# A change to a kernel

A Trainium2 kernel in raw Bass. Each change is traced through the code before it is run; then its result is given, and at the end why.

## The inputs

From the reference program:

~~~python
D_MODEL = 1024
BATCH = 1
SEQ = 256
DEPTH = 2
DEC_BATCH = 8
DEC_SEQ = 4
PAST_LEN = 1024
PAGE_SIZE = 128
HEAD_DIM = 64
H_FOX = 4
H_DIL = 4
H_DELTA = 8
W_FOX = H_FOX * HEAD_DIM
W_DIL = H_DIL * HEAD_DIM
W_DELTA = H_DELTA * HEAD_DIM
FOX_QBLK = 128
FOX_FORGET_BIAS = (2.0, 5.0, 8.0, 11.0)
DIL_PATTERNS = ((128, 1), (512, 4), (2048, 16))
DIL_WIN_MAX = 2048
DELTA_CHUNK = 64
CONV_W = 4
CONV_CH = 3 * W_DELTA
IN_SIZES = (3 * W_FOX, H_FOX, 3 * W_DIL, CONV_CH, H_DELTA, H_DELTA, W_DELTA)
IN_WIDTH = 3 * W_FOX + H_FOX + 3 * W_DIL + CONV_CH + 2 * H_DELTA + W_DELTA
PEER_HEADS = 8
PEER_NKEYS = 128
PEER_EXPERTS = PEER_NKEYS * PEER_NKEYS
PEER_QDIM = 256
PEER_HALF = PEER_QDIM // 2
PEER_TOPK = 16
PEER_TOK_BLK = 256
NORM_EPS = 1e-6
L2_EPS = 1e-6
NEG_INF = -1e30
kernel_name = 'hymba_fox_dilated_gdn_peer_step'
~~~

The reference program's inputs, by name, type and shape:

~~~text
x_prompt: float32 [1, 256, 1024]
x_sample: float32 [8, 4, 1024]
cache_fox_kv: float32 [2, 80, 128, 2, 4, 64]
cache_fox_logf: float32 [2, 80, 128, 4]
cache_dil_kv: float32 [2, 8, 1024, 2, 4, 64]
state_delta: float32 [2, 8, 8, 64, 64]
state_conv: float32 [2, 8, 3, 1536]
page_table: int32 [8, 8]
norm_mix: float32 [2, 1024]
w_in: float32 [2, 1024, 3604]
b_fox_f: float32 [2, 4]
conv_w: float32 [2, 4, 1536]
a_log: float32 [2, 8]
dt_bias: float32 [2, 8]
delta_norm: float32 [2, 64]
w_out: float32 [2, 1024, 1024]
norm_ffn: float32 [2, 1024]
peer_wq: float32 [2, 1024, 2048]
peer_keys: float32 [2, 8, 2, 128, 128]
peer_u: float32 [2, 16384, 1024]
peer_v: float32 [2, 16384, 1024]
norm_final: float32 [1024]
~~~

## The kernel

This version passes the check below. Parts that the changes do not touch are left out, as marked.

~~~python
from contextlib import ExitStack
import numpy as np
import concourse.bass as bass
from concourse import mybir
from concourse.alu_op_type import AluOpType as ALU
F32 = mybir.dt.float32
U32 = mybir.dt.uint32
I32 = mybir.dt.int32
ACT = mybir.ActivationFunctionType
AX = mybir.AxisListType
P = 128
D = 1024
DC = D // P
SEQ = 256
B = 8
T = 4
NS = B * T
# ... lines 18 to 21 left out
HD = 64
# ... lines 23 to 25 left out
NH = 8
# ... lines 27 to 33 left out
UNITS = [(0, h) for h in range(NH)] + [(1, h) for h in range(NH - 1)] + [(2, 0), (2, 1), (1, NH - 1)]
NU, NV, ND = 7, 7, 8
NUNITS = len(UNITS)
ROWS = NUNITS * TOPK
ADDED = [ROWS - TOPK + k for k in range(1, TOPK, 2)]
SUMMED = [i for i in range(ROWS) if i not in ADDED]
# ... lines 40 to 47 stand in the diff
        names += [f"q{g}"] + [f"k{g}.{p}" for p in range(4 * B + 2)] + [f"e{g}.{j}" for j in range(3)]
        names += [f"pt{g}", f"pt{g}_r"] + [f"v{g}.{p}" for p in range(2 * B)] + [f"b{g}.{j}" for j in range(3)]
# ... lines 50 to 56 stand in the diff
    rows |= {f"y{p}": 8 for p in range(8)} | {f"f{p}": 14 for p in range(8)}
    at, slots = 0, {}
    for name in names:
        slots[name] = at
        at += rows.get(name, 3)
    span, end = LAST_SLOT - FIRST_SLOT, slots[names[-1]]
    return {name: FIRST_SLOT + s * span // end for name, s in slots.items()}
SLOT = sample_stages()
# ... lines 65 to 74 left out
    while any(d is not None for d in due):
# ... lines 76 to 84 left out
def shape_constants():
    def dist_table(q, k):
        d = q[:, None] - k[None, :]
        ok = d >= 0
        cnt = ((d <= 128).astype(float) + ((d % 4 == 0) & (d <= 512)) + ((d % 16 == 0) & (d <= 2048))) * ok
        return d, cnt
    r = np.arange(P)
    keep, mix, smix = {}, {}, {}
    keep["ident"] = np.eye(P)
    keep["ones"] = np.ones((P, P))
    keep["iota16"] = np.tile(np.arange(16), (P, 1))
    keep["own_row"] = (r[:, None] % NS == np.arange(NS)[None, :]).astype(float)
    gt = (r[:, None] > r[None, :]).astype(float)
    mix["neg_le"] = -(r[:, None] <= r[None, :]).astype(float)
    mix["neg_one"] = -np.ones((P, P))
    same = r[:, None] // 64 == r[None, :] // 64
    mix["le64"] = ((r[:, None] <= r[None, :]) & same).astype(float)
    mix["gt64"] = ((r[:, None] > r[None, :]) & same).astype(float)
    i, j = r[:, None] % 64, np.arange(64)[None, :]
# ... lines 104 to 110 stand in the diff
    smix["lev1s"], smix["lev2s"] = mix["lev1"][:, 0:NS], mix["lev2"][:, 0:NS]
    smix["colb"] = np.tile((np.arange(NS)[None, :] // T == np.arange(B)[:, None]).reshape(1, -1).astype(float), (P, 1))
    mix["half"] = np.concatenate([np.tile((r < 64)[:, None], (1, 64)), np.tile((r >= 64)[:, None], (1, 64))], 1)
    dd, cc = [], []
    for qt in range(2):
        d, cnt = dist_table(128 * qt + r, np.arange(SEQ))
        dd.append(np.where(cnt > 0, d, 1e32))
        cc.append(cnt)
    mix["pdist"] = np.concatenate(dd, 1)
    mix["pcnt"] = np.concatenate(cc, 1)
    mix["causal"] = np.where(r[None, :] <= r[:, None], 0.0, NEG)
    rb, rh, rt = r // 16, (r % 16) // 4, r % 4
    kb, kt = np.arange(NS) // T, np.arange(NS) % T
    mine = (rb[:, None] == kb[None, :]) & (kt[None, :] <= rt[:, None])
    smix["smask"] = np.where(mine, 0.0, NEG)
    smix["neg_le4"] = np.zeros((P, NS))
    smix["neg_le4"][:NS] = -((kb[:, None] == kb[None, :]) & (kt[:, None] <= kt[None, :])).astype(float)
    pos = np.concatenate([(16 * np.arange(32)[:, None] + np.arange(4)[None, :]).ravel(), np.arange(512, PAST)])
# ... lines 129 to 138 left out
    for part in (keep, mix | smix):
        at = 0
# ... lines 141 to 145 left out
class Banks:
    def __init__(self, filled, drained, psum):
        self.filled, self.drained, self.psum = filled, drained, psum
        self.at, self.uses, self.where, self.among = 0, [0] * 8, {}, tuple(range(8))
    def plan(self, name, i, n=1, banks=None):
        got = []
        if banks is None:
            banks = [self.among[(self.at + m) % len(self.among)] for m in range(n)]
            self.at += n
        for b in banks:
            got.append((b, self.uses[b]))
            self.uses[b] += 1
        self.where[(name, i)] = got
    def ap(self, name, i=0, k=0):
        return self.psum[:, self.where[(name, i)][k][0], :]
    def full_sem(self, name, i=0, k=0):
        return self.filled[self.where[(name, i)][k][0]]
    def out_sem(self, name, i=0, k=0):
        return self.drained[self.where[(name, i)][k][0]]
    def wait_free(self, eng, l, name, i=0, k=0):
        b, o = self.where[(name, i)][k]
        if l * self.uses[b] + o > 0:
            eng.wait_ge(self.drained[b], l * self.uses[b] + o)
    def wait_full(self, eng, l, name, i=0, k=0):
        b, o = self.where[(name, i)][k]
        eng.wait_ge(self.filled[b], l * self.uses[b] + o + 1)
    def wait_out(self, eng, l, name, i=0, k=0):
        b, o = self.where[(name, i)][k]
        eng.wait_ge(self.drained[b], l * self.uses[b] + o + 1)
# ... lines 175 to 177 left out
    def by(self, ins):
        self.given += 1
        ins.then_inc(self.sem, self.step)
        return ins
    def wait(self, eng, l, k):
        eng.wait_ge(self.sem, l * (self.n * self.step) + k * self.step)
# ... lines 184 to 186 left out
    def by(self, ins):
        self.given += 1
        ins.then_inc(self.sem, 1)
# ... lines 190 to 192 left out
def build(nc, a, where):
    ctx = ExitStack()
    with ctx:
# ... lines 196 to 199 left out
        KEEPW, MIXW, SMIXW = a["c_keep"].shape[1], where["le4"][0], where["ones_gt"][0] - where["le4"][0]
# ... lines 201 to 204 left out
        ARENAW = 37376
        keep = sb("keep", [P, KEEPW])
# ... lines 207 to 209 left out
        arena = sb("arena", [P, ARENAW])
        psum = ctx.enter_context(nc.psum_tensor("psum", [P, 8, 512], F32))
# ... lines 212 to 222 left out
        ident, ones, iota16, own_row, rowb = (K(n) for n in ("ident", "ones", "iota16", "own_row", "rowb"))
# ... lines 224 to 232 left out
        S_AT, A_AT, W_AT, V_AT, C_AT, M_AT, L_AT = 0, 3328, 14336, 22528, 30720, 34816, 36864
# ... lines 234 to 251 left out
        def CS(name):
            o, w = where[name]
            return smix[:, o - MIXW:o - MIXW + w]
# ... lines 255 to 264 left out
        dl, db, de = Area(arena, A_AT, W_AT), Area(side, 0, SIDEW), Area(arena, C_AT + MIXW, M_AT)
        hTflat = hT[:, :, :].rearrange("p c n -> p (c n)")
        KEPT, WORK = ("attnT", "TT", "qeT", "nwT", "vb", "kd"), ("GG", "EX", "EXI", "LT", "kT", "qe", "kb", "kbe")
        per = [dict(zip(KEPT, [dl.take(512) for _ in KEPT])) for _ in range(2)]
        for t, area in ((0, dl), (1, db)):
            per[t].update(zip(WORK, [area.take(512) for _ in WORK]))
            per[t].update(kq=db.take(1024), T0=per[t]["qe"], P1=per[t]["kT"])
        decayed, st = db.take(256), db.take(256)
        vnw = [db.take(512), db.take(512)]
        otok = [db.take(512), db.take(512)]
        eglT = de.take(16)
        sd = Area(arena, A_AT, W_AT)
        s0 = sd.take(4096)
        nwm_at = sd.at
# ... lines 279 to 289 stand in the diff
        lfb = de.take(1024).rearrange("p (t h q) -> p t h q", t=2, h=4)
        ab = Area(hTflat, 0, DC * N)
        SMp = [ab.take(512).rearrange("p (a k) -> p a k", a=2) for _ in range(2)]
        PRp = [ab.take(512).rearrange("p (a k) -> p a k", a=2) for _ in range(2)]
        PTp = [area.take(512).rearrange("p (g a q) -> p g a q", g=2, a=2) for area in (dl, de)]
        at = Area(arena, 1280, W_AT)
        lfr = at.take(1024).rearrange("p (g r) -> p g r", g=PAGES)
        PTs = lfr
        ones_gt = arena[:, at.at:at.at + 1024]
        PRs = at.take(1056)
        SNs = at.take(32)
        at.take(256)
        NR = 3
        ring = [at.take(2048).rearrange("p (k c) -> p k c", c=256) for _ in range(NR)]
        kt_at = at.at
        KT = [at.take(2048).rearrange("p (g k) -> p g k", g=2) for _ in range(2)]
        gain_s, qTs = arena[:, kt_at:kt_at + D], arena[:, kt_at + D:kt_at + D + 16 * NS].rearrange(
# ... lines 307 to 310 left out
        QZ = hTflat[:, 256:2304].rearrange("p (g b r) -> p g b r", g=2, b=B)
# ... lines 312 to 346 left out
        bk = Banks(filled, drained, psum)
        sigs = {}
        def sig(name, n, step=1):
            sigs[name] = Signal(sem(name), n, step)
            return sigs[name]
# ... lines 352 to 378 left out
        conv_done = sig("conv_done", 3)
        silu_done = sig("silu_done", 3)
        tile_rows = sig("tile_rows", 3)
        gg_ready = sig("gg_ready", 3)
        lm_ready = [sig("lm_ready0", 6), sig("lm_ready1", 6), sig("lm_ready2", 2)]
# ... lines 384 to 390 stand in the diff
        gain_s_loaded = sig("gain_s_loaded", 1, 16)
        tile_summed = sig("tile_summed", 1)
        vnm_ready = sig("vnm_ready", 2)
        s0_loaded = sig("s0_loaded", 8, 16)
        states_ready = sig("states_ready", 2)
# ... lines 396 to 472 left out
        bk.among, bk.at = tuple(range(6)), 0
# ... lines 474 to 479 left out
        bk.among, bk.at = (6, 7), 0
# ... lines 481 to 485 left out
        bk.among, bk.at = tuple(range(8)), 0
# ... lines 487 to 503 left out
        GROUP_OF = [g for g, (i0, i1) in enumerate(QGROUPS) for _ in range(i0 // 2, i1 // 2)]
        LASTG = len(QGROUPS) - 1
        for g, (i0, i1) in enumerate(QGROUPS):
            if g:
                for i in range(i0, i1):
                    bk.plan("qf", i)
                for t in range(2):
# ... lines 511 to 516 stand in the diff
            bk.plan("st", 4 + h)
        bk.plan("oT", 2)
        bk.plan("lfT", 0)
        for g in range(2):
            bk.plan("SS", g, banks=(2, 3))
# ... lines 522 to 573 left out
        def ring_loads(eng, l):
            for i, key in enumerate(PIECES):
                ring_free(eng, l, i)
                dst, landed = ring[i % NR], ring_loaded[i % NR]
                if key[0] == 0:
                    _, kv, b = key
                    for pg in range(PAGES):
                        page = eng.value_load(ptab[0:1, b * PAGES + pg:b * PAGES + pg + 1], min_val=0,
                                              max_val=NPOOL - 1)
                        src = a["cache_fox_kv"].rearrange("l n s k h d -> (l n) s k (h d)")[
                            bass.ds(page + l * NPOOL, 1), :, kv, :].rearrange("o s c -> (o s) c")
                        eng.dma_start(dst[:, pg, :], src).then_inc(landed, 16)
                elif key[0] == 1:
                    _, kv, b = key
                    src = row0(l, a["cache_dil_kv"])[:, b, :, kv].rearrange("o s h d -> (o s) (h d)")
# ... lines 589 to 592 left out
                else:
                    src = row0(l, a["w_out" if key[0] == "wo" else "peer_wq"]).rearrange(
                        "o (c p) n -> (o p) c n", p=P)[:, :, 256 * key[1]:256 * key[1] + 256]
                    eng.dma_start(dst[:, 0:DC, :], src).then_inc(landed, 16)
# ... lines 597 to 601 left out
        def _(sp):
            def load_w(l, i):
                c0, w = CHUNKS[i]
                src = row0(l, a["w_in"]).rearrange("o (c p) n -> (o p) c n", p=P)[:, :, c0:c0 + w]
                sp.dma_start(wchunk(i), src).then_inc(w_loaded[i % 3], 16)
            sp.dma_start(keep[:, :], a["c_keep"]).then_inc(keep_loaded, 16)
            for t, (n0, r) in enumerate(TILES):
                src = a["x_prompt"][0, n0:n0 + r, :] if t < 2 else a["x_sample"].rearrange("b t d -> (b t) d")
                sp.dma_start(x[0:r, t, :], src).then_inc(x_loaded, 16)
# ... lines 611 to 673 left out
        def _(pool):
# ... lines 675 to 710 left out
            for l in range(DEPTH):
# ... lines 712 to 717 left out
                for t in range(3):
# ... lines 719 to 721 left out
                    for g, name in ((0, "fox_kv"), (1, "dil_kv")):
                        dst = row0(l, outs[name + ("_prompt" if t < 2 else "_sample")])\
# ... lines 724 to 748 left out
                pool.tensor_scalar(pidx[:, 0:1], pidx[:, 0:1], float(NPOOL), None, ALU.add).then_inc(pidx_moved, 1)
# ... lines 750 to 752 left out
            for t, (n0, r) in enumerate(TILES):
                dst = outs["y_prompt"][0, n0:n0 + r, :] if t < 2 else outs["y_sample"].rearrange("b t d -> (b t) d")
                pool.wait_ge(final_ready, t + 1)
                pool.dma_start(dst, arena[0:r, D * (t + 1):D * (t + 2)]).then_inc(y_stored, 16)
            pool.wait_ge(y_stored, 48)
        @block.tensor
        def _(pe):
            pe.wait_ge(keep_loaded, 16)
            def mm(out, lhsT, rhs, start=True, stop=True):
                return pe.matmul(out, lhsT, rhs, start=start, stop=stop)
            def transposes(l, name, i, k, pieces):
# ... lines 764 to 769 left out
                last.then_inc(bk.full_sem(name, i, k), 1)
# ... lines 771 to 776 left out
            def token_rows(l, name, t, chunk, c0, w):
# ... lines 778 to 782 left out
                last.then_inc(bk.full_sem(name, t), 1)
            def feature_rows(l, chunk, i0):
                w_wait(pe, l, chunk)
                for i in range(i0, i0 + 4):
# ... lines 787 to 791 left out
                    last.then_inc(bk.full_sem("pT", i), 1)
# ... lines 793 to 831 left out
            def each_block(l, name, i, parts):
# ... lines 833 to 838 left out
                last.then_inc(bk.full_sem(name, i), 1)
            def prompt_tile(l, t):
# ... lines 841 to 844 left out
                mm(bk.ap("gcs", t)[:, 8:16], C("gt64"), lgv[:, t, 4:12]).then_inc(bk.full_sem("gcs", t), 1)
# ... lines 846 to 848 left out
                mm(bk.ap("dec", t), C("gt64"), q["GG"]).then_inc(bk.full_sem("dec", t), 1)
# ... lines 850 to 855 left out
                for kind in range(3):
                    bk.wait_out(pe, l, "tr", (t, kind))
# ... lines 858 to 860 left out
                for k in range(4):
                    for c in range(2):
                        for p in range(2):
# ... lines 864 to 866 left out
                            if (k, c) == (3, 1):
                                last.then_inc(bk.full_sem("kk", t, p), 1)
# ... lines 869 to 886 left out
                for c in range(2):
                    bk.wait_free(pe, l, "wT", t, c)
                for h in range(NH):
                    for c in range(2):
# ... lines 891 to 893 left out
                        if h == NH - 1:
                            last.then_inc(bk.full_sem("wT", t, c), 1)
                each_block(l, "u", t, lambda rows, cols: (q["TT"][rows, cols], q["vb"][rows, cols]))
            def each_head(l, name, i, parts):
# ... lines 898 to 901 left out
                last.then_inc(bk.full_sem(name, i), 1)
            def sample_tile(l):
# ... lines 904 to 910 left out
                mm(bk.ap("gcs", t)[0:NS, 8:16], gt, lgv[0:NS, t, 4:12]).then_inc(bk.full_sem("gcs", t), 1)
# ... lines 912 to 920 left out
                for kind in range(3):
                    bk.wait_out(pe, l, "tr", (t, kind))
# ... lines 923 to 927 left out
                last.then_inc(bk.full_sem("kk", t), 1)
# ... lines 929 to 944 left out
            def delta_chunks(l):
                for c in range(4):
# ... lines 947 to 954 left out
                    for k in range(2):
                        bk.wait_out(pe, l, "wT", t, k)
                    bk.wait_out(pe, l, "tr", (t, 3))
                    for p in range(2):
                        bk.wait_free(pe, l, "vn", c, p)
                    for k in range(4):
                        for p in range(2):
# ... lines 962 to 965 left out
                            if k == 3:
                                last.then_inc(bk.full_sem("vn", c, p), 1)
                    for p in range(2):
                        bk.wait_free(pe, l, "oo", c, p)
# ... lines 970 to 979 left out
                    for p in range(2):
                        bk.wait_out(pe, l, "vn", c, p)
                    for h in range(NH):
                        last = mm(bk.ap("st", c)[64 * (h % 2):64 * (h % 2) + 64, (h // 2) * HD:(h // 2 + 1) * HD],
                                  q["kd"][rows, h * HD:(h + 1) * HD], vnw[t][rows, h * HD:(h + 1) * HD])
                    last.then_inc(bk.full_sem("st", c), 1)
                    yield chunk_time(c, 2)
                    query_state.wait(pe, l, 2 * c + 2)
                    for k in range(4):
                        for p in range(2):
                            cols = slice((2 * k + p) * HD, (2 * k + p + 1) * HD)
                            last = mm(bk.ap("oo", c, p)[rows, k * HD:(k + 1) * HD], q["attnT"][rows, cols],
                                      vnw[t][rows, cols], False, k == 3)
                            if k == 3:
                                last.then_inc(bk.full_sem("oo", c, p), 1)
            def output_norms(l):
                for t in range(2):
                    yield norm_time(t, 5)
                    onorm_ready.wait(pe, l, t + 1)
                    transposes(l, "oT", t, 0, [otok[t][:, k * P:(k + 1) * P] for k in range(4)])
# ... lines 1000 to 1027 stand in the diff
                    vnm_ready.wait(pe, l, h // 4 + 1)
                    bk.wait_free(pe, l, "st", 4 + h)
                    mm(bk.ap("st", 4 + h)[0:HD, :], q["kd"][0:NS, h * HD:(h + 1) * HD],
                       vnm[0:NS, (h % 4) * 512:(h % 4 + 1) * 512]).then_inc(bk.full_sem("st", 4 + h), 1)
                yield SLOT["oT"]
                onorm_ready.wait(pe, l, 3)
                transposes(l, "oT", 2, 0, [otok[2][0:NS, k * P:(k + 1) * P] for k in range(4)])
            def mixers(l):
# ... lines 1036 to 1042 left out
                last.then_inc(bk.full_sem("gl"), 1)
                gm_ready.wait(pe, l, 1)
                bk.wait_free(pe, l, "gls")
                mm(bk.ap("gls")[0:HD, 0:64], ones[0:NS, 0:HD], gm[0:NS, :]).then_inc(bk.full_sem("gls"), 1)
                merge(prompt_tile(l, 0), prompt_tile(l, 1), delta_chunks(l), output_norms(l), prompt_attention(l))
            def prompt_scores(l, u):
                g, hp, qt = u // 4, (u // 2) % 2, u % 2
                KW = P * (qt + 1)
                for ah in range(2):
# ... lines 1052 to 1061 left out
                    last.then_inc(bk.full_sem("S", (u, ah)), 1)
# ... lines 1063 to 1067 left out
            def prompt_outputs(l, u):
# ... lines 1069 to 1074 left out
                last.then_inc(bk.full_sem("O", u), 1)
# ... lines 1076 to 1095 left out
            def sample_attention(l, g):
                nk = PAGES if g == 0 else DILK
                widths = (512, 512) if g == 0 else (512, 128)
                def scores(p):
# ... lines 1100 to 1109 left out
                    if fin:
                        last.then_inc(bk.full_sem("SS", g, k), 1)
# ... lines 1112 to 1128 left out
                last.then_inc(bk.full_sem("SN", g), 1)
# ... lines 1130 to 1150 left out
                last.then_inc(bk.full_sem("OS", g), 1)
# ... lines 1152 to 1164 left out
            def sample_queries(l):
                for p in range(8):
# ... lines 1167 to 1177 left out
                    if p % 2:
                        last.then_inc(bk.full_sem("ys", i), 1)
# ... lines 1180 to 1182 left out
                for p in range(8):
# ... lines 1184 to 1193 left out
                    last.then_inc(bk.full_sem("qfs", p), 1)
# ... lines 1195 to 1201 left out
                last.then_inc(bk.full_sem("scs"), 1)
# ... lines 1203 to 1209 left out
            def out_half(l, t, hf):
# ... lines 1211 to 1216 left out
                last.then_inc(bk.full_sem("y", 2 * t + hf), 1)
            def scores(l, t, g):
# ... lines 1219 to 1223 left out
                last.then_inc(bk.full_sem("sc", (t, g)), 1)
            def first_queries(l, t):
# ... lines 1226 to 1228 left out
                for i in range(2):
# ... lines 1230 to 1235 left out
                    last.then_inc(bk.full_sem("qfirst", (t, i)), 1)
# ... lines 1237 to 1240 left out
            def retrieval(l):
# ... lines 1242 to 1250 left out
                for g, (i0, i1) in enumerate(QGROUPS):
                    if g == 0:
                        continue
                    for i in range(i0, i1):
# ... lines 1255 to 1260 left out
                        last.then_inc(bk.full_sem("qf", i), 1)
# ... lines 1262 to 1298 left out
        def _(act):
            def out_of(l, name, i, k, dst, src, func=ACT.Copy, scale=1.0):
                bk.wait_full(act, l, name, i, k)
                act.activation(dst, src, func, scale=scale).then_inc(bk.out_sem(name, i, k), 1)
# ... lines 1303 to 1305 left out
            def project(l):
# ... lines 1307 to 1313 left out
                last.then_inc(bk.out_sem("csT"), 1)
                for t, (n0, r) in enumerate(TILES):
                    bk.wait_full(act, l, "fv", t)
                    act.activation(kvr[t][0:r, 0, 256:512], bk.ap("fv", t)[0:r, 0:256], ACT.Copy)
                    act.activation(fraw[0:r, 4 * t:4 * t + 4], bk.ap("fv", t)[0:r, 256:260], ACT.Copy)\
                        .then_inc(bk.out_sem("fv", t), 1)
# ... lines 1320 to 1328 left out
                for i in range(8):
                    bk.wait_full(act, l, "pT", i)
                    scale = 0.125 if i % 4 < 2 else 1.0
                    act.activation(qkTp[:, i, :], bk.ap("pT", i)[:, 0:SEQ], ACT.Copy, scale=scale)
                    act.activation(qkTs[:, i, :], bk.ap("pT", i)[:, SEQ:N], ACT.Copy, scale=scale)\
                        .then_inc(bk.out_sem("pT", i), 1)
# ... lines 1335 to 1339 left out
                def conv_in(i0):
                    for i in range(i0, i0 + 4):
                        bk.wait_full(act, l, "pT", i)
                        act.activation(cT[:, i - 8, 3:3 + SEQ], bk.ap("pT", i)[:, 0:SEQ], ACT.Copy)
                        act.activation(seq[:, i - 8, :, 3:7], bk.ap("pT", i)[:, SEQ:N].rearrange(
                            "p (b s) -> p b s", b=B), ACT.Copy).then_inc(bk.out_sem("pT", i), 1)
# ... lines 1346 to 1364 left out
                for t, (n0, r) in enumerate(TILES):
                    out_of(l, "tk", (2, t), 0, tok[t][0:r, 2, :], bk.ap("tk", (2, t))[0:r, :])
            def prompt_tile(l, t):
                q = per[t]
                yield tile_time(t, 1)
                out_of(l, "gcs", t, 0, egv[:, t, :], bk.ap("gcs", t)[:, 0:16], ACT.Exp)
# ... lines 1371 to 1373 left out
                out_of(l, "dec", t, 0, q["EX"], bk.ap("dec", t), ACT.Exp)
                yield tile_time(t, 3)
                for kind, dst in enumerate((q["kT"], q["kq"][:, 0:512], q["kq"][:, 512:1024], q["qeT"])):
                    out_of(l, "tr", (t, kind), 0, dst, bk.ap("tr", (t, kind)))
                for n, s in enumerate(LEV[t]):
                    if n:
                        yield tile_time(t, 4 + 2 * n)
                        out_of(l, "p1", (t, s), 0, q["P1"], bk.ap("p1", (t, s)))
                yield tile_time(t, 16)
                for c in range(2):
# ... lines 1384 to 1389 stand in the diff
                ms_ready.wait(act, l, 9 + 1)
                root_ready.by(act.activation(qkss[0][0:NS, :], qkss[0][0:NS, :], ACT.Sqrt))
# ... lines 1392 to 1403 stand in the diff
                    yield chunk_time(c, 2)
                    by_pair = otok[t].rearrange("q (k p v) -> q p k v", p=2, v=HD)
                    for p in range(2):
                        out_of(l, "oo", c, p, by_pair[rows, p], bk.ap("oo", c, p)[rows, 0:256].rearrange(
                            "q (k v) -> q k v", v=HD))
            def output_norms(l):
                for t in range(2):
# ... lines 1411 to 1414 left out
                    out_of(l, "oT", t, 0, mixTp[:, 4:8, P * t:P * t + P],
                           bk.ap("oT", t).rearrange("p (c n) -> p c n", c=4))
            def mixers(l):
                out_of(l, "gl", 0, 0, eglT, bk.ap("gl")[:, 0:16], ACT.Exp)
                out_of(l, "gls", 0, 0, eglS[0:HD, :], bk.ap("gls")[0:HD, 0:64], ACT.Exp)
# ... lines 1420 to 1430 left out
            def prompt_attention(l):
                for u in range(8):
# ... lines 1433 to 1450 left out
                    last.then_inc(bk.out_sem("O", u), 1)
            def sample_attention(l, g):
                if g == 0:
# ... lines 1454 to 1459 left out
                    last.then_inc(bk.out_sem("lfT"), 1)
# ... lines 1461 to 1467 left out
                if g == 0:
                    for k in range(2):
                        bk.wait_full(act, l, "SS", 0, k)
                        act.activation(PRs[:, 512 * k:512 * k + 512], bk.ap("SS", 0, k), ACT.Exp, bias=mneg[:, 0:1],
                                       accum_out=den[:, k:k + 1]).then_inc(bk.out_sem("SS", 0, k), 1)
# ... lines 1473 to 1487 left out
                last.then_inc(bk.out_sem("OS", g), 1)
# ... lines 1489 to 1525 left out
            def expert_weights(l):
# ... lines 1527 to 1534 left out
                for n, (t, h) in enumerate(UNITS):
# ... lines 1536 to 1538 left out
                    for k in range(TOPK):
# ... lines 1540 to 1542 left out
                        if i in SUMMED:
# ... lines 1544 to 1547 left out
                            act.activation(diag[s % ND][:, 0:m], ident if t < 2 else own_row, ACT.Copy,
                                           scale=coefs[:, i:i + 1]).then_inc(diag_ready, 1)
# ... lines 1550 to 1564 left out
        def _(dve):
# ... lines 1566 to 1571 left out
            def tt(out, in0, in1, op):
                return v.tensor_tensor(out, in0, in1, op)
# ... lines 1574 to 1585 left out
            def mix_norm(l, between):
# ... lines 1587 to 1593 left out
                for t, (n0, r) in enumerate(TILES):
                    for hf in range(2):
                        bk.wait_full(dve, l, "xT_mix", 2 * t + hf)
                        tt(hT[:, 4 * hf:4 * hf + 4, n0:n0 + r],
                           bk.ap("xT_mix", 2 * t + hf)[:, 0:4 * r].rearrange("p (c n) -> p c n", c=4),
                           gain[:, 48 + 4 * hf:52 + 4 * hf][:, :, None].to_broadcast([P, 4, r]), ALU.mult)\
                            .then_inc(bk.out_sem("xT_mix", 2 * t + hf), 1)
            def ffn_norm(l, t):
                for hf in range(2):
                    part = x[:, t, 512 * hf:512 * hf + 512]
                    bk.wait_full(dve, l, "y", 2 * t + hf)
                    tt(part, part, bk.ap("y", 2 * t + hf), ALU.add).then_inc(bk.out_sem("y", 2 * t + hf), 1)
# ... lines 1606 to 1610 left out
                v.tensor_copy(hT[:, 0:4, P * t:P * t + P], bk.ap("xT_ffn", 2 * t).rearrange("p (c n) -> p c n", c=4))\
                    .then_inc(bk.out_sem("xT_ffn", 2 * t), 1)
# ... lines 1613 to 1626 left out
            def project(l):
                pad_zeroed.by(v.memset(cT[:, :, 0:3], 0.0))
                def gains():
                    bk.wait_full(dve, l, "vecT")
                    v.tensor_copy(gain[:, 0:56], bk.ap("vecT")[:, 0:56]).then_inc(bk.out_sem("vecT"), 1)
# ... lines 1632 to 1688 left out
            def prompt_tile(l, t):
# ... lines 1690 to 1704 left out
                for p in range(2):
# ... lines 1706 to 1708 left out
                    tt(by_pair(q["attnT"], p), pair[:, 1], by_pair(q["EXI"], p), ALU.mult)\
                        .then_inc(bk.out_sem("kk", t, p), 1)
                for p in range(2):
                    bk.wait_out(dve, l, "kk", t, p)
                T, TT = q["T0"], q["TT"]
# ... lines 1714 to 1721 left out
                bk.wait_full(dve, l, "tr", (t, 3))
                tt(heads(T), own("id_own"), heads(bk.ap("p1", (t, 1))), ALU.subtract)\
                    .then_inc(bk.out_sem("p1", (t, 1)), 1)
                bk.wait_out(dve, l, "p1", (t, 1))
                level_blocks(1)
                for n, s in enumerate(LEV[t]):
# ... lines 1728 to 1734 left out
                    if s != LEV[t][-1]:
# ... lines 1736 to 1738 left out
                        tt(T, T, bk.ap("dd", (t, s)), ALU.subtract).then_inc(bk.out_sem("dd", (t, s)), 1)
# ... lines 1740 to 1742 left out
                    tt(TT, TT, bk.ap("dt", (t, s)), ALU.subtract).then_inc(bk.out_sem("dt", (t, s)), 1)
            def sample_tile(l):
# ... lines 1745 to 1764 left out
                tt(heads(q["attnT"][0:r, 0:w], W), pair[:, 1], heads(q["EXI"][0:r, 0:w], W), ALU.mult)\
                    .then_inc(bk.out_sem("kk", t), 1)
                bk.wait_out(dve, l, "kk", t)
                T, TT = q["T0"][0:r, 0:w], q["TT"][0:r, 0:w]
# ... lines 1769 to 1777 left out
                tt(heads(T, W), idb, heads(bk.ap("p1", (t, 1))[0:r, 0:w], W), ALU.subtract)\
                    .then_inc(bk.out_sem("p1", (t, 1)), 1)
# ... lines 1780 to 1783 left out
                tt(TT, TT, bk.ap("dt", (t, 2))[0:r, 0:w], ALU.subtract).then_inc(bk.out_sem("dt", (t, 2)), 1)
            def output_norm(l, t, r):
                for c, k in (((2 * t, 0), (2 * t, 1), (2 * t + 1, 0), (2 * t + 1, 1)) if t < 2 else ((4, 0),)):
                    bk.wait_out(dve, l, "oo", c, k)
# ... lines 1788 to 1800 left out
            def delta_chunks(l):
                for c in range(4):
# ... lines 1803 to 1813 left out
                    for p in range(2):
                        bk.wait_full(dve, l, "vn", c, p)
                        tt(by_pair[0][rows, p], by_pair[1][rows, p],
                           bk.ap("vn", c, p)[rows, 0:256].rearrange("q (k v) -> q k v", v=HD), ALU.add)\
                            .then_inc(bk.out_sem("vn", c, p), 1)
# ... lines 1819 to 1821 left out
                    tt(st, decayed, bk.ap("st", c)[:, 0:256], ALU.add).then_inc(bk.out_sem("st", c), 1)
# ... lines 1823 to 1829 left out
            def mixers(l):
                state_zeroed.by(v.memset(st, 0.0))
                gates_ready.wait(dve, l, 1)
                gm_ready.by(tt(gm[0:NS, :].rearrange("p (b h) -> p b h", b=B),
                               rowb[0:NS, :][:, :, None].to_broadcast([NS, B, NH]),
                               lgv[0:NS, 2, 4:12][:, None, :].to_broadcast([NS, B, NH]), ALU.mult))
# ... lines 1836 to 1848 stand in the diff
                                  vnw[2][0:NS, (4 * hf + h) * HD:(4 * hf + h + 1) * HD][:, None, :]
# ... lines 1850 to 1866 stand in the diff
                vnm_ready.by(spread_values(0, 2))
                states = s0[0:HD, :].rearrange("p (g v) -> p g v", v=HD)
                for j in range(4):
                    yield SLOT[f"sc{j}"]
                    if j == 0:
                        bk.wait_full(dve, l, "oo", 4)
                        bk.wait_out(dve, l, "gls")
                        s0_loaded.wait(dve, l, 8)
                    dve_step.by(tt(states[:, 16 * j:16 * j + 16], states[:, 16 * j:16 * j + 16],
                                   eglS[0:HD, 16 * j:16 * j + 16][:, :, None].to_broadcast([HD, 16, HD]), ALU.mult))
                settle()
                for h in range(NH):
                    yield SLOT[f"ad{h}"]
                    bk.wait_full(dve, l, "st", 4 + h)
                    own = s0[0:HD, :].rearrange("p (b h v) -> p b h v", b=B, h=NH)[:, :, h, :]
                    tt(own, own, bk.ap("st", 4 + h)[0:HD, :].rearrange("p (b v) -> p b v", b=B), ALU.add)\
                        .then_inc(bk.out_sem("st", 4 + h), 1)
# ... lines 1884 to 1895 left out
            def prompt_unit(l, u):
# ... lines 1897 to 1899 left out
                for ah in range(2):
# ... lines 1901 to 1909 left out
                    last.then_inc(bk.out_sem("S", (u, ah)), 1)
# ... lines 1911 to 1931 left out
            def sample_attention(l, g):
# ... lines 1933 to 1951 left out
                for p in range(1, 4 * B, 2):
# ... lines 1953 to 1955 left out
                    v.tensor_copy(KT[b % 2][:, hp, 512:512 + w2], bk.ap("kTs", (g, b), 2 * hp + 1)[:, 0:w2])\
                        .then_inc(bk.out_sem("kTs", (g, b), 2 * hp + 1), 1)
# ... lines 1958 to 1961 left out
                if g == 0:
                    tt(SNs, bk.ap("SN", 0)[:, 0:NS], CS("smask"), ALU.add).then_inc(bk.out_sem("SN", 0), 1)
# ... lines 1964 to 1971 left out
                else:
                    wd = DILK * P + NS
                    tt(PRs[:, 0:512], bk.ap("SS", 1, 0), CS("sbias")[:, 0:512], ALU.add)\
                        .then_inc(bk.out_sem("SS", 1, 0), 1)
                    tt(PRs[:, 512:640], bk.ap("SS", 1, 1)[:, 0:128], CS("sbias")[:, 512:640], ALU.add)\
                        .then_inc(bk.out_sem("SS", 1, 1), 1)
                    tt(PRs[:, 640:672], bk.ap("SN", 1)[:, 0:NS], CS("sbias")[:, 640:672], ALU.add)\
                        .then_inc(bk.out_sem("SN", 1), 1)
# ... lines 1980 to 1995 left out
                last.then_inc(bk.out_sem("OT", g), 1)
            def sample_queries(l):
                for i in range(4):
# ... lines 1999 to 2001 left out
                    tt(part, part, bk.ap("ys", i)[0:NS, 0:256], ALU.add).then_inc(bk.out_sem("ys", i), 1)
# ... lines 2003 to 2005 left out
                row, scale = x[0:NS, 2, :], ms[0:NS, 2:3]
# ... lines 2007 to 2015 left out
                v.tensor_copy(hTs, bk.ap("xTs")[:, 0:DC * NS].rearrange("p (c n) -> p c n", c=DC))\
                    .then_inc(bk.out_sem("xTs"), 1)
# ... lines 2018 to 2023 left out
            def diag_of(rows, hp, h):
                at = QZ[rows, hp, 0, 4 * h:4 * h + 4]
                return bass.AP(tensor=at.tensor, offset=at.offset, ap=[[DC * N, HD], [P + 16, B], [1, 4]])
            def pick(l, n):
# ... lines 2028 to 2084 left out
                tt(expert[:, cols], ij[:, 0, :], ij[:, 1, :], ALU.add).then_inc(expert_ready, 1)
                yield
            def expert_dots(l):
                first_of_1 = TOPK * (NH + 1)
                def dot(n, k):
# ... lines 2090 to 2094 left out
                    v.tensor_tensor_reduce(ubuf[i % NU], ubuf[i % NU], hrow[:, t, :], 1.0, 0.0, ALU.mult,
                                                       ALU.add, dots[:, i:i + 1]).then_inc(dot_done, 1)
# ... lines 2097 to 2161 left out
            for t, (n0, r) in enumerate(TILES):
# ... lines 2163 to 2166 left out
                ts(ms[0:r, t:t + 1], ms[0:r, t:t + 1], 1.0 / D, ALU.mult, EPS, ALU.add).then_inc(final_ms, 1)
# ... lines 2168 to 2172 left out
                tt(row, row, arena[0:r, 0:D], ALU.mult).then_inc(final_ready, 1)
# ... lines 2174 to 2185 left out
def kernel(**inputs):
# ... lines 2187 to 2196 left out
    aps["outs"] = {name: nc.dram_tensor("out_" + name, shape, F32, kind="ExternalOutput").ap() for name, shape in _OUTS}
# ... lines 2198 to 2200 left out
~~~

## The check

Each version is built for the chip and then run in the instruction-level simulator with its race detector on. The run must end, and the outputs must be finite and agree with the reference within bounds. A version can fail by a data race, a semaphore race, a deadlock, NaN or inf, wrong values, a read of memory that it has not written, or a refusal by the build. The simulator fills memory that was never written with NaN and refuses most reads of bytes that still belong to an earlier tile. The race detector takes semaphore waits and drains, with what follows from them, as order. Queue order serves between TensorE's matmuls and transposes, except in the row-tile case below; on another engine it does not order a compute instruction's write after an earlier compute instruction's read, whatever the distance. It also counts as data races, when nothing orders them, two engines on one PSUM bank and 32-partition quadrant, reads included; two matmuls from different row tiles of one tiling mode into one bank and quadrant; and two Pool instructions in which different Q7 cores both read or both write the same 16 partitions, the cores being counted from each operand's start partition. A wait on an engine's compute instruction covers its earlier compute instructions. Most reads of SBUF or PSUM bytes last written under another tensor's name are refused, padding included.

## Change 1, to the kernel above

~~~diff
--- before.py
+++ after.py
@@ -40,8 +40,8 @@
 FIRST_SLOT, LAST_SLOT = 1, (UNITS.index((2, 0)) - 3) * TOPK - 1
 def sample_stages():
     names = ["gcs", "gcs_r", "rows", "dec_r", "tr_r", "kk", "kk_r", "p1", "p1_r", "p2", "p2_r", "dt", "dt_r", "wT",
-             "wT_r", "sp0", "sp1"]
-    names += [f"vn{h}" for h in range(NH)] + ["vn_r"] + [f"oo{h}" for h in range(NH)]
+             "wT_r"]
+    names += [f"{s}{h}" for h in range(NH) for s in ("cs", "se")] + ["vn", "vn_r", "oo", "oo1"]
     names += [f"sc{j}" for j in range(4)] + [f"ad{h}" for h in range(NH)]
     names += ["no0", "no1", "no2", "no3", "oT", "oT_r", "lf", "lf_r", "lf2", "lf3"]
     for g in range(2):
@@ -50,7 +50,6 @@
     names += [f"y{p}" for p in range(9)] + ["r0", "r1", "r2", "xT", "xT_r"] + [f"f{p}" for p in range(9)]
     names += ["scs", "scs_r"]
     rows = {"dec_r": 12, "lf2": 18, "lf3": 16, "pt0": 8, "pt1": 6, "xT": 4, "scs": 12}
-    rows |= {f"{s}{h}": 5 for s in ("vn", "oo") for h in range(NH)}
     rows |= {f"sc{j}": 4 for j in range(4)} | {f"ad{j}": 4 for j in range(2, 6)}
     rows |= {f"k0.{p}": 8 for p in range(4 * B)} | {f"k1.{p}": 2 if p % 2 else 8 for p in range(4 * B)}
     rows |= {f"v0.{p}": 8 for p in range(2 * B)} | {f"v1.{p}": 4 if p % 2 else 8 for p in range(2 * B)}
@@ -104,7 +103,7 @@
     mix["le_own"], mix["id_own"] = (i <= j).astype(float), (i == j).astype(float)
     for s in (1, 2, 4, 8, 16, 32):
         mix[f"lev{s}"] = ((i // (2 * s) == j // (2 * s)) & (i % (2 * s) < s) & (j % (2 * s) >= s)).astype(float)
-    keep["rowb"] = (r[:, None] // T == np.arange(B)[None, :]).astype(float)
+    keep["rowb"] = (r[:, None] % NS // T == np.arange(B)[None, :]).astype(float)
     same = r[:, None] // T == r[None, :NS] // T
     smix["le4"] = ((r[:, None] <= r[None, :NS]) & same).astype(float)
     smix["gt4"] = ((r[:, None] > r[None, :NS]) & same).astype(float)
@@ -279,11 +278,15 @@
         half1 = [sd.take(n) for n in (512, 512, 512, 256, 256)]
         qem_at = sd.at
         half2 = [sd.take(n) for n in (1024, 256, 256, 256, 256)]
-        nwm, qem = arena[:, nwm_at:nwm_at + 2048], arena[:, qem_at:qem_at + 2048]
-        vnm = nwm
+        vnm, own_sum = arena[:, nwm_at:nwm_at + 2048], arena[:, qem_at:qem_at + 512]
+        crossed = [arena[:, nwm_at + 512 * i:nwm_at + 512 * i + 512] for i in range(2)]
         per.append(dict(zip(("kb", "kbe", "qe", "kT", "T0"), half1)) | dict(zip(("LT", "GG", "EX", "EXI", "P1"), half2))
                    | dict(zip(("attnT", "TT", "qeT", "nwT", "vb", "kd", "kq"),
                               [sd.take(n) for n in (256,) * 4 + (512,) * 3])))
+        at_qe = sd.at - 512 * 3 - 256 * 2
+        nq = arena[:, at_qe:at_qe + 512].rearrange("p (h s n) -> p h s n", h=NH, s=2)
+        per[2].update(nwT=nq[:, :, 0, :], qeT=nq[:, :, 1, :])
+        s0h = s0.rearrange("p (b h v) -> p h b v", b=B, h=NH)
         sb2 = Area(arena, C_AT - 1024, C_AT)
         vnw.append(sb2.take(512))
         otok.append(sb2.take(512))
@@ -384,7 +387,7 @@
         query_state = sig("query_state", 8)
         gm_ready = sig("gm_ready", 1)
         state_zeroed = sig("state_zeroed", 1)
-        spread_ready = sig("spread_ready", 2)
+        own_ready = sig("own_ready", 1)
         smix_loaded = sig("smix_loaded", 1, 16)
         ones_gt_loaded = sig("ones_gt_loaded", 1, 16)
         sstored = sig("sstored", 8, 16)
@@ -511,6 +514,8 @@
                     bk.plan("sc", (t, g))
         bk.among, bk.at = (2, 3, 4, 5, 6, 7), 0
         plan_tile(2)
+        for h in range(NH):
+            bk.plan("cs", h)
         bk.plan("vn", 4)
         bk.plan("oo", 4)
         for h in range(NH):
@@ -1000,28 +1005,29 @@
             def delta_sample(l):
                 q = per[2]
                 for h in range(NH):
-                    yield SLOT[f"vn{h}"]
+                    yield SLOT[f"cs{h}"]
                     if h == 0:
                         s0_loaded.wait(pe, l, 8)
-                        spread_ready.wait(pe, l, 1)
-                        bk.wait_free(pe, l, "vn", 4)
-                    o = bk.ap("vn", 4)[0:NS, h * HD:(h + 1) * HD]
-                    mm(o, q["TT"][0:NS, h * NS:(h + 1) * NS], q["vb"][0:NS, h * HD:(h + 1) * HD], True, False)
-                    for b in range(B):
-                        last = mm(o, nwm[0:HD, (h * B + b) * NS:(h * B + b + 1) * NS],
-                                  s0[0:HD, b * 512 + h * HD:b * 512 + (h + 1) * HD], False, b == B - 1)
+                        bk.wait_out(pe, l, "tr", (2, 3))
+                        bk.wait_out(pe, l, "wT", 2)
+                    bk.wait_free(pe, l, "cs", h)
+                    mm(bk.ap("cs", h)[0:2 * NS, :], nq[0:HD, h].rearrange("p s n -> p (s n)"), s0h[0:HD, h])\
+                        .then_inc(bk.full_sem("cs", h), 1)
+                yield SLOT["vn"]
+                own_ready.wait(pe, l, 1)
+                bk.wait_free(pe, l, "vn", 4)
+                mm(bk.ap("vn", 4)[0:NS, :], ident[0:NS, 0:NS], own_sum[0:NS, :], True, False)
+                for h in range(NH):
+                    last = mm(bk.ap("vn", 4)[0:NS, h * HD:(h + 1) * HD], q["TT"][0:NS, h * NS:(h + 1) * NS],
+                              q["vb"][0:NS, h * HD:(h + 1) * HD], False, h == NH - 1)
                 last.then_inc(bk.full_sem("vn", 4), 1)
+                yield SLOT["oo"]
+                bk.wait_free(pe, l, "oo", 4)
+                bk.wait_out(pe, l, "vn", 4)
+                mm(bk.ap("oo", 4)[0:NS, :], ident[NS:2 * NS, NS:2 * NS], own_sum[NS:2 * NS, :], True, False)
                 for h in range(NH):
-                    yield SLOT[f"oo{h}"]
-                    if h == 0:
-                        spread_ready.wait(pe, l, 2)
-                        bk.wait_free(pe, l, "oo", 4)
-                        bk.wait_out(pe, l, "vn", 4)
-                    o = bk.ap("oo", 4)[0:NS, h * HD:(h + 1) * HD]
-                    for b in range(B):
-                        mm(o, qem[0:HD, (h * B + b) * NS:(h * B + b + 1) * NS],
-                           s0[0:HD, b * 512 + h * HD:b * 512 + (h + 1) * HD], b == 0, False)
-                    last = mm(o, q["attnT"][0:NS, h * NS:(h + 1) * NS], vnw[2][0:NS, h * HD:(h + 1) * HD], False, True)
+                    last = mm(bk.ap("oo", 4)[0:NS, h * HD:(h + 1) * HD], q["attnT"][0:NS, h * NS:(h + 1) * NS],
+                              vnw[2][0:NS, h * HD:(h + 1) * HD], False, h == NH - 1)
                 last.then_inc(bk.full_sem("oo", 4), 1)
                 for h in range(NH):
                     yield SLOT[f"sc{h}" if h < 4 else f"ad{h - 2}"]
@@ -1384,6 +1390,8 @@
                     out_of(l, "wT", t, c, q["nwT"][:, 256 * c:256 * c + 256], bk.ap("wT", t, c)[:, 0:256], scale=-1.0)
                 out_of(l, "u", t, 0, q["vb"], bk.ap("u", t))
             def sample_tile(l):
+                def by_head(ap):
+                    return ap.rearrange("p (h n) -> p h n", h=NH)
                 t, w, q = 2, NH * NS, per[2]
                 yield SLOT["gcs_r"]
                 out_of(l, "gcs", t, 0, egv[0:NS, t, :], bk.ap("gcs", t)[0:NS, 0:16], ACT.Exp)
@@ -1392,12 +1400,13 @@
                 yield SLOT["dec_r"]
                 out_of(l, "dec", t, 0, q["EX"][0:NS, 0:w], bk.ap("dec", t)[0:NS, 0:w], ACT.Exp)
                 yield SLOT["tr_r"]
-                for kind, dst in enumerate((q["kT"], q["kq"], q["kq"][:, w:], q["qeT"])):
+                for kind, dst in enumerate((q["kT"], q["kq"], q["kq"][:, w:])):
                     out_of(l, "tr", (t, kind), 0, dst[0:HD, 0:w], bk.ap("tr", (t, kind))[0:HD, 0:w])
+                out_of(l, "tr", (t, 3), 0, q["qeT"][0:HD], by_head(bk.ap("tr", (t, 3))[0:HD, 0:w]))
                 yield SLOT["p2_r"]
                 out_of(l, "p1", (t, 2), 0, q["P1"][0:NS, 0:w], bk.ap("p1", (t, 2))[0:NS, 0:w])
                 yield SLOT["wT_r"]
-                out_of(l, "wT", t, 0, q["nwT"][0:HD, 0:w], bk.ap("wT", t)[0:HD, 0:w], scale=-1.0)
+                out_of(l, "wT", t, 0, q["nwT"][0:HD], by_head(bk.ap("wT", t)[0:HD, 0:w]), scale=-1.0)
             def delta_chunks(l):
                 for c in range(4):
                     t, rows = c // 2, slice(64 * (c % 2), 64 * (c % 2) + 64)
@@ -1836,13 +1845,6 @@
                 lfb_ready.by(v.tensor_copy(lfb, lgv[:, 0:2, 0:4][:, :, :, None].to_broadcast([P, 2, 4, P])))
                 merge(prompt_tile(l, 0), prompt_tile(l, 1), delta_chunks(l), output_norms(l), prompt_attention(l))
             def delta_sample(l):
-                colb = CS("colb").rearrange("p (b n) -> p b n", b=B)
-                def per_sequence(out, src, h0):
-                    for h in range(h0, h0 + 4):
-                        last = tt(out[0:HD, h * B * NS:(h + 1) * B * NS].rearrange("p (b n) -> p b n", b=B),
-                                  src[0:HD, h * NS:(h + 1) * NS][:, None, :].to_broadcast([HD, B, NS]),
-                                  colb[0:HD], ALU.mult)
-                    return last
                 def spread_values(hf, h0):
                     for h in range(h0, h0 + 2):
                         last = tt(vnm[0:NS, 512 * h:512 * h + 512].rearrange("p (b v) -> p b v", b=B),
@@ -1850,17 +1852,18 @@
                                   .to_broadcast([NS, B, HD]),
                                   rowb[0:NS, :][:, :, None].to_broadcast([NS, B, HD]), ALU.mult)
                     return last
-                yield SLOT["sp0"]
-                bk.wait_out(dve, l, "wT", 2)
-                bk.wait_out(dve, l, "tr", (2, 3))
-                per_sequence(nwm, per[2]["nwT"], 0)
-                yield SLOT["sp1"]
-                spread_ready.by(per_sequence(nwm, per[2]["nwT"], 4))
-                yield SLOT["vn0"]
-                per_sequence(qem, per[2]["qeT"], 0)
-                yield SLOT["vn1"]
-                spread_ready.by(per_sequence(qem, per[2]["qeT"], 4))
-                yield SLOT["oo0"]
+                for h in range(NH):
+                    yield SLOT[f"se{h}"]
+                    bk.wait_full(dve, l, "cs", h)
+                    tt(crossed[h % 2][0:2 * NS, :].rearrange("p (b v) -> p b v", b=B),
+                       bk.ap("cs", h)[0:2 * NS, :].rearrange("p (b v) -> p b v", b=B),
+                       rowb[0:2 * NS, :][:, :, None].to_broadcast([2 * NS, B, HD]), ALU.mult)\
+                        .then_inc(bk.out_sem("cs", h), 1)
+                    bk.wait_out(dve, l, "cs", h)
+                    last = v.tensor_reduce(own_sum[0:2 * NS, h * HD:(h + 1) * HD], crossed[h % 2][0:2 * NS, :].rearrange(
+                        "p (b v) -> p v b", b=B), AX.X, ALU.add)
+                own_ready.by(last)
+                yield SLOT["oo"]
                 bk.wait_out(dve, l, "vn", 4)
                 spread_values(0, 0)
                 yield SLOT["oo1"]
~~~

### Trace

**Step 1. The hunks, in order.**
- `sample_stages` names: `sp0`, `sp1` and the `vn{h}`, `oo{h}` slots go. `cs{h}`/`se{h}` pairs, `vn`, `oo` and `oo1` come in, and the row weights of 5 for `vn{h}`/`oo{h}` go.
- `rowb`: now `r % NS // T`, so rows 32 and up hold copies of rows 0 to 31.
- Buffers: `nwm` and `qem` go. `vnm` (2048 words at `nwm_at`), `own_sum` (512 at `qem_at`), `crossed[0..1]` (512 each at `nwm_at`), `nq`, and new `nwT`/`qeT` and `s0h` views come in.
- Signals: `spread_ready` (2) becomes `own_ready` (1).
- Bank plan: eight `cs` entries among banks 2 to 7, before `vn` 4 and `oo` 4.
- TensorE `delta_sample`: one matmul per head into `cs`, then `vn` and `oo` seeded through `ident` matmuls.
- ScalarE `sample_tile`: `qeT` and `nwT` are evacuated per head into the strided views.
- VectorE `delta_sample`: mask and reduce per head, then the value spread.

**Step 2. Slots.** The new code reads `cs{h}`, `se{h}`, `vn`, `oo` and `oo1`, and all are in `names`. `rows.get(name, 3)` gives weight 3 to those without an entry. The list places `cs0, se0, cs1, se1, …, vn, vn_r, oo, oo1`, which is the order of producers and consumers. Any use of a removed slot in left-out lines cannot be seen.

**Step 3. `rowb`.** `r[:, None] % NS // T` groups as `(r % 32) // 4`. Row 0 gives 0, row 31 gives 7, row 32 gives 0 and row 63 gives 7. The old readers printed, `gm` and `spread_values`, take `[0:NS]`, where nothing changed.

**Step 4. Addresses.** `sd` starts at 3328. `s0` takes it to 7424 (`nwm_at`), `half1` (2048 words) to 9472 (`qem_at`), `half2` (2048) to 11520. The last takes are 4 × 256 + 3 × 512 = 2560, ending at 14080, below `W_AT` = 14336. `at_qe` = 14080 − 1536 − 512 = 12032, and `qeT` starts at 11520 + 512 = 12032. So `nq` covers exactly the old `qeT` and `nwT`, with 8 × 2 × 32 = 512 words.

**Step 5. Evacuation into `nq`.** `out_of(l, "tr", (t, 3), 0, q["qeT"][0:HD], by_head(...))` has `[64, 8, 32]` on both sides, as does `wT`. All 512 columns of partitions 0 to 63 are written before the first `cs`, which holds `bk.wait_out(pe, l, "tr", (2, 3))` and `bk.wait_out(pe, l, "wT", 2)`.

**Step 6. The `cs` matmuls.** The stationary operand is `[64, 64]`, with columns 0 to 31 from `nwT` and 32 to 63 from `qeT`. The moving operand `s0h[0:HD, h]` is `[64, 8, 64]`, 512 columns, one bank. Output rows are 0 to 63. Eight entries rotate over six banks, so two entries reuse banks, and `bk.wait_free(pe, l, "cs", h)` stands before each. The VectorE multiply frees a bank with `then_inc(bk.out_sem("cs", h), 1)`. That balances.

**Step 7. Does `crossed` overwrite bytes still being read?** At h = 0 and 1 it lands on the old `kb` and `kbe`. `wait_full("cs", h)` follows all earlier TensorE work, and that matmul waited on ScalarE's `wT` evacuation. At h = 2 the write reuses `crossed[0]`, which the reduce of h = 0 read. VectorE has by then passed `bk.wait_out(dve, l, "cs", 1)`, on an instruction queued after that reduce. At h = 7 the reduce of h = 5 is likewise covered by the wait on `cs` 6. The multiply-to-reduce dependency is closed by the `wait_out` of the same h.

**Step 8. `own_sum` and `own_ready`.** Eight reduces fill columns 0 to 511 of partitions 0 to 63. The view `"p (b v) -> p v b"` puts `b` innermost, and `AX.X` reduces it. `own_ready.by(last)` sits on h = 7, one increment against n = 1, and covers the earlier reduces. TensorE reads `own_sum` after `own_ready.wait(pe, l, 1)`.

**Step 9. `vnm` over `crossed`.** `spread_values(0, 0)` writes words 0 to 1023, both `crossed` halves. It follows `bk.wait_out(dve, l, "vn", 4)`. That drain needs the `vn` matmuls, which waited for `own_ready`, so every reduce is done.

**Step 10. The `vn` group.** The seed is `mm(bk.ap("vn", 4)[0:NS, :], ident[0:NS, 0:NS], own_sum[0:NS, :], True, False)`, operands on partitions 0 to 31. The eight adds use `q["TT"][0:NS, ...]` and `q["vb"][0:NS, ...]`, also partitions 0 to 31. All nine use row tile 0, so queue order suffices and the single start over 512 columns is right.

**Step 11. The `oo` group: is its accumulation in one row tile too?** The seed is `mm(bk.ap("oo", 4)[0:NS, :], ident[NS:2 * NS, NS:2 * NS], own_sum[NS:2 * NS, :], True, False)`. Its operands start at partition 32, with K = 32 and M = 32, output partitions 0 to 31: tile (32, 0) of the 32 × 32 mode. Start partition 32 is a legal tile position.

The next matmul, h = 0, takes `q["attnT"][0:NS, 0:32]` and `vnw[2][0:NS, 0:64]`: K = 32, M = 32, tile (0, 0) of the same mode, into columns 0 to 63 of the same bank and quadrant. The middle trip h = 4 writes columns 256 to 319 and h = 7 writes 448 to 511, all from row tile 0.

**Step 12. Does anything order the seed before them?** Both waits, `bk.wait_free(pe, l, "oo", 4)` and `bk.wait_out(pe, l, "vn", 4)`, stand before the seed. The seed increments no semaphore, and only `for h in range(NH):` lies between it and h = 0. There is no yield there either, so nothing is inserted. The Trainium skill's PSUM page says two TensorE writes from different row tiles into one bank × quadrant collide and that software must synchronise them. The removed code had no such pair: its `qem[0:HD]` and `attnT[0:NS]` operands both started at partition 0. The suspicion stands.

**Step 13. Forecast.** The addresses, the `crossed` rotation, the `vnm` reuse, the bank counts and the `vn` group hold on the printed lines. The `oo` seed from row tile 32 and the adds from row tile 0 share a bank and quadrant unordered, on every schedule. The race detector should report this as a data race at the sample `oo` group of the first layer.

Verdict before the run: it fails with a data race (chance of passing: 4 in 100).

### Result

The version failed with a data race.

~~~text
PsumBankConflict: PSUM bank conflict (core 0): PE WRITE(psum) and the earlier PE WRITE(psum) both use PSUM bank 4, partitions 0-31, and nothing orders them: the earlier instruction is PE instruction #1558 and engine PE is only synchronized with PE instructions through #1555. PSUM collision: two Tensor Engine matmuls from different row tiles (stationary operands at SBUF partitions 32 and 0, tiling mode 32x32) write the same PSUM bank quadrant (partitions 0-31 and 0-31) without ordering. The PE array runs different row tiles of one tiling mode concurrently; on trn2 this is NRT error 1004 (PSUM_COLLISION) at 4 or more fp32 columns per matmul and silently wrong sums at 1-2 columns.
Prior Instruction I-11185 :  PE Matmult wait:S[bank_drained3]>=29 out=[dt.float32@psum_set+2048:[[4096, 32], [1, 512]]] in=[dt.float32@arena_set+1205504:[[37376, 32], [1, 512]], dt.float32@keep_set+10016:[[312, 32], [1, 32]]] start_tensor_calc=True stop_tensor_calc=False tile_size=(32, 32) tile_position=(32, 0) 
Current Instruction I-11186 :  PE Matmult out=[dt.float32@psum_set+2048:[[4096, 32], [1, 64]]] in=[dt.float32@arena_set+29696:[[37376, 32], [1, 64]], dt.float32@arena_set+11520:[[37376, 32], [1, 32]]] start_tensor_calc=False stop_tensor_calc=False tile_size=(32, 32) tile_position=(0, 0) 
~~~

## Trying a fix

Steps 11 and 12 found it: PE I-11185 is the `oo` seed at tile_position (32, 0), I-11186 the h = 0 add at (0, 0), both writing bank 4, partitions 0-31. The seed must start at row 0; contracting all 64 partitions of `own_sum` does that without a wait.

~~~diff
--- before.py
+++ after.py
@@ -1025,5 +1025,5 @@
                 bk.wait_free(pe, l, "oo", 4)
                 bk.wait_out(pe, l, "vn", 4)
-                mm(bk.ap("oo", 4)[0:NS, :], ident[NS:2 * NS, NS:2 * NS], own_sum[NS:2 * NS, :], True, False)
+                mm(bk.ap("oo", 4)[0:NS, :], ident[0:2 * NS, NS:2 * NS], own_sum[0:2 * NS, :], True, False)
                 for h in range(NH):
                     last = mm(bk.ap("oo", 4)[0:NS, h * HD:(h + 1) * HD], q["attnT"][0:NS, h * NS:(h + 1) * NS],
~~~

Columns 32 to 63 of `ident` over rows 0 to 63 still select rows 32 to 63 of `own_sum`; rows 0 to 31 are written and meet zeros. Seed and adds now start at partition 0, K = 64 beside K = 32, as the removed `qem` and `attnT` matmuls did in this bank. No count or space changes. The remaining risk is a later fault that the stopped run hid, such as in the value spread or the second layer. Chance of passing: 88 in 100.

The patched version passed the check.

The run confirms the repair under the check; it was not run on a chip. The patch cures the fault, adds no wait and keeps every part of the change. The `vn` seed needs no mending: its operands already start at partition 0. "The seed must start at row 0" is too strong, since ordering the adds after it would also do. "in this bank" is false: the eight `cs` entries shift `oo` 4 by two in the six-bank rotation.

## Why change 1 failed

The deciding rule is that of the PSUM page: matmuls from different row tiles of one tiling mode may not write one bank and quadrant unordered, and TensorE queue order does not serve there. The failing version would harm a chip: the page gives error 1004 at 4 or more fp32 columns.

The trace in hindsight. The forecast was right; steps 11 and 12 decided it. Step 4's addresses agree with the message: 32 × 37376 + 9472 = 1205504 for the seed's `own_sum`, and 11520 for `attnT`. The patched version keeps the slots, the `crossed` rotation, the `vnm` reuse and the bank plan, and it passes, which settles those doubts for the check.

To carry over. When a change makes two matmuls write one PSUM bank and quadrant, compare the start partitions of their SBUF operands: different row tiles of one tiling mode need an ordering that TensorE queue order does not give.
